# A change to a kernel

A Trainium2 kernel in raw Bass. Each change is traced through the code before it is run; then its result is given, and at the end why.

## The inputs

From the reference program:

~~~python
D_MODEL = 1024
BATCH = 1
SEQ = 256
DEPTH = 2
DEC_BATCH = 8
DEC_SEQ = 1
PAST_LEN = 2048
PAGE_SIZE = 128
S5_WIDTH = D_MODEL // 2
S5_GROUP = 16
S5_GROUPS = S5_WIDTH // S5_GROUP
S5_STATE = 64
GDN_HEAD_DIM = 128
GDN_WIDTH = D_MODEL // 2
GDN_HEADS = GDN_WIDTH // GDN_HEAD_DIM
GDN_CONV = 4
GDN_CHUNK = 64
QKV_WIDTH = 3 * GDN_WIDTH
D_FF = (7 * D_MODEL) // 2
N_EXPERTS = 8
TOP_K = 2
N_DENSE = (DEPTH + 1) // 2
N_MOE = DEPTH // 2
N_MOD = 6
NORM_EPS = 1e-6
L2_EPS = 1e-6
IN_SIZES = (S5_WIDTH, QKV_WIDTH, GDN_WIDTH, GDN_HEADS, GDN_HEADS, D_MODEL, D_MODEL)
IN_COLS = S5_WIDTH + QKV_WIDTH + GDN_WIDTH + 2 * GDN_HEADS + 2 * D_MODEL
kernel_name = 'hybrid_s5_gdn_adaln_moe_step'
~~~

The reference program's inputs, by name, type and shape:

~~~text
x_prompt: float32 [1, 256, 1024]
x_sample: float32 [8, 1, 1024]
c_prompt: float32 [1, 1024]
c_sample: float32 [8, 1024]
state_s5_re: float32 [2, 8, 32, 64]
state_s5_im: float32 [2, 8, 32, 64]
state_gdn: float32 [2, 8, 4, 128, 128]
state_conv: float32 [2, 8, 3, 1536]
g_mix: float32 [2, 1024]
g_ffn: float32 [2, 1024]
g_final: float32 [1024]
w_ada: float32 [2, 1024, 6144]
b_ada: float32 [2, 6144]
w_in: float32 [2, 1024, 4616]
s5_lambda_re: float32 [2, 32, 64]
s5_lambda_im: float32 [2, 32, 64]
s5_log_dt: float32 [2, 32]
s5_b_re: float32 [2, 32, 64, 16]
s5_b_im: float32 [2, 32, 64, 16]
s5_c_re: float32 [2, 32, 16, 64]
s5_c_im: float32 [2, 32, 16, 64]
s5_d: float32 [2, 512]
w_s5_glu: float32 [2, 512, 2048]
gdn_conv_w: float32 [2, 4, 1536]
gdn_a_log: float32 [2, 4]
gdn_dt_bias: float32 [2, 4]
gdn_norm_w: float32 [2, 128]
w_gdn_out: float32 [2, 512, 1024]
w_out: float32 [2, 1024, 1024]
w_ffn_gate_up: float32 [1, 1024, 7168]
w_ffn_down: float32 [1, 3584, 1024]
w_router: float32 [1, 1024, 8]
b_router: float32 [1, 8]
w_exp_gate_up: float32 [1, 8, 1024, 7168]
w_exp_down: float32 [1, 8, 3584, 1024]
~~~

## The kernel

This version passes the check below. Parts that the changes do not touch are left out, as marked.

~~~python
import math
from contextlib import ExitStack
import numpy as np
import concourse.bass as bass
from concourse import mybir
ALU = mybir.AluOpType
ACT = mybir.ActivationFunctionType
AX = mybir.AxisListType
F32 = mybir.dt.float32
F32R = mybir.dt.float32r
I32 = mybir.dt.int32
P = 128
D = 1024
SEQ = 256
NB = 8
N = SEQ + NB
KD = D // P
DEPTH = 2
S5W = D // 2
G5, C5, ST = 32, 16, 64
UT = S5W // P
JT = G5 * ST // P
HD = 128
NH = 4
QT = 3 * NH
TAPS = 4
HALF = SEQ // 2
NC = SEQ // HALF
# ... lines 29 to 35 stand in the diff
RING = 7
SPL = 4
ADA_T = 6 * D // P
ADA_S = KD * 2
# ... lines 40 to 51 left out
OUT_S, OUT_POOL = KD * NH // SLOT + KD, 5
UP_S, DOWN_S = 2 * FT * KD // SLOT, FT * KD // SLOT
FFN_S = UP_S + DOWN_S
MIX0_END = ADA_S * (2 + len(ADA_IN[0])) + MIX_S
# ... lines 56 to 62 stand in the diff
               ("lam_re", JT), ("lam_im", JT), ("log_dt", JT), ("a_log", NH), ("dt_bias", NH), ("g_final", KD),
               ("b_router", NE), ("quad", 4)):
    COLS[_n] = (_at, _w)
    _at += _w
NCOL = _at
MASKS = ["ident", "upper", "strict", "blk", "blkT", "lev0", "lev1", "lev2"]
BASE = 16
def trunk_program(nc, x_in, c_in, cols_in, masks_in, iota_in, sel_in, bpk_in, cpk_in, bt_in, s5s_in, gdn_in, conv_in,
                  wab_in, wr_in, w_in, y_out, s5_out, gdnp_out, gdns_out, conv_out):
    with ExitStack() as ctx:
        def sb(name, shape, dt=F32):
            return ctx.enter_context(nc.sbuf_tensor(name, shape, dt))
        sems = {}
        def sem(name):
            if name not in sems:
                sems[name] = ctx.enter_context(nc.semaphore(name))
            return sems[name]
        xT = sb("xT", [P, KD, N])
        hT = sb("hT", [P, KD, N])
# ... lines 82 to 85 left out
        ring = sb("ring", [P, RING, SLOT * P])
# ... lines 87 to 90 left out
        cols = sb("cols", [P, DEPTH, NCOL])
        masks = sb("masks", [P, len(MASKS), P])
        selw = sb("selw", [P, NE, NE])
# ... lines 94 to 96 left out
        whi = sb("whi", [P, SPL, SLOT * P], F32R)
        wlo = sb("wlo", [P, SPL, SLOT * P], F32R)
        s5s = sb("s5s", [P, DEPTH, JT, 2, NB])
        conv0 = sb("conv0", [P, DEPTH, QT, NB, 3])
        wab = sb("wab", [P, DEPTH, KD, 2 * NH])
        wr = sb("wr", [P, KD, NE])
# ... lines 103 to 124 left out
        ywt = sb("ywt", [P, 1])
        bank = [ctx.enter_context(nc.psum_tensor(f"bank{b}", [P, 512], F32)) for b in range(8)]
        where = lambda t: nc.lookup_mls(t).memorylocations[0].addr
        arena_at, slab_at = where(arena), where(slab)
        def over(name, shape, base, at, dt=F32R):
            return nc.alloc_sbuf_tensor_at(name, shape, dt, offset=base + 4 * at)
# ... lines 131 to 133 left out
        ident, upper, strict, blk, blkT = (masks[:, i, :] for i in range(5))
        def ar(at, *shape):
            n = int(np.prod(shape))
            v = arena[:, at:at + n]
            if len(shape) == 2:
                return v.rearrange("p (a b) -> p a b", b=shape[1])
            if len(shape) == 3:
                return v.rearrange("p (a b c) -> p a b c", b=shape[1], c=shape[2])
            return v
        B1 = 1024
# ... lines 144 to 161 left out
        s0 = ar(5 * B1, NH * NB, P)
# ... lines 163 to 176 left out
        mg, lg = over("mg", [P, KD, N], slab_at, NH * (3 + N) + 4), over("lg", [P, KD, N], where(hT), 0)
        upairs = ((where(bpk), 0, where(ckk), 0), (where(cpk), 0, where(bt), 0), (arena_at, 12 * B1, arena_at, 13 * B1))
        usplit = [(over(f"uhi{i}", [P, SLOT * P], a, b), over(f"ulo{i}", [P, SLOT * P], c, e))
                  for i, (a, b, c, e) in enumerate(upairs)]
# ... lines 181 to 191 stand in the diff
        dsel = over("dsel", [P, 3, PAIR], arena_at, at_e + 4 * CH + D + N)
        dw = ar(at_e + 4 * CH + D + N + 3 * PAIR, 3, CAP)
        iota = ar(at_e + 4 * CH + D + N + 3 * PAIR + 3 * CAP, PASSES * CAP)
# ... lines 195 to 218 left out
        def taken(eng, name):
# ... lines 220 to 225 stand in the diff
        stream = Stream()
        def weights(pe):
            r = stream.pos % RING
            if stream.blk == 0:
                pe.wait_ge(landed[r], 16 * (stream.pos // RING + 1))
# ... lines 231 to 235 left out
        def mm(pe, out, rhs, start, stop):
            first = stream.blk == 0
# ... lines 238 to 249 left out
        def takes(eng, ins, name):
# ... lines 251 to 273 stand in the diff
                body(e, e, e // 2, e, e % 2, None)
            body.finish(NE)
            eng.wait_ge(sem("cnt_done"), 1)
            most = eng.value_load(cnt[0:1, 0:1])
            with eng.If(most > CAP):
                with eng.Fori(1, PASSES) as a:
                    body.begin(a * (NE + 1), a * (NP + 1), a)
                    with eng.Fori(0, NP) as i:
                        for s in range(2):
                            body(a * NE + i * 2 + s, a * (NE + 1) + i * 2 + s, a * (NP + 1) + i, i * 2 + s, s, a)
# ... lines 284 to 293 stand in the diff
            for step, n in UNITS.items():
# ... lines 295 to 312 left out
        def _(pe):
# ... lines 314 to 321 left out
                        ins.then_inc(sem("spl_used"), SPL - 1)
# ... lines 323 to 747 left out
                        ins.then_inc(sem("spl_used"), 1)
                return ins
            def dense():
                drained()
                BODY = 4 * RING
                with pe.Fori(0, UP_S // BODY) as it:
                    for s in range(BODY):
                        f, half = s // 2, s % 2
                        pe.wait_ge(sem("lo_done"), it * BODY + (s + 1))
                        if half == 0:
                            pe.wait_ge(sem("act_done"), it * (BODY // 2) + f if f >= 2 else it * (BODY // 2 - 1 + f) + 1)
# ... lines 759 to 764 left out
                        if half:
                            ins.then_inc(sem("up_full"), 1)
                for m in range(KD):
                    if m >= 2:
                        pe.wait_ge(sem("down_taken"), m - 1)
                    for k in range(FT):
                        b = m * FT + k
                        s, i = UP_S + b // SLOT, b % SLOT
                        if i == 0:
                            pe.wait_ge(sem("lo_done"), s + 1)
                        if m == 0 and k % 2 == 0:
                            pe.wait_ge(sem("al_done"), k + 2)
                        ins = split_product(bank[4 + m % 2][:, 0:N], lambda t: t[:, s % SPL, i * P:(i + 1) * P],
                                            ahi[:, k, :], alo[:, k, :], k == 0, k == FT - 1, i == 0)
                    ins.then_inc(sem("down_full"), 1)
# ... lines 780 to 786 stand in the diff
                    pe.wait_ge(sem("h_act"), 2 * KD + k + 1)
# ... lines 788 to 810 left out
                        ins = pe.matmul(o, upper[0:m, 0:m], rt[0:m, g, :], start=g == 0, stop=True)
# ... lines 812 to 829 stand in the diff
                    pe.wait_ge(sem("down_taken"), g * KD + (KD + m - 1))
                    pe.matmul(bank[4 + m % 2][:, 0:N], yh[:, m * P:(m + 1) * P], dcT[:, :], start=True, stop=False)
                    pe.matmul(bank[4 + m % 2][:, 0:N], yl[:, m * P:(m + 1) * P], dcT[:, :],
# ... lines 833 to 843 stand in the diff
                                pe.wait_ge(sem("ye_done"), g * 2 + m // 4 + 1)
# ... lines 845 to 855 left out
                            ins.then_inc(sem("smp_full"), 1)
# ... lines 857 to 896 stand in the diff
                        pe.wait_ge(sem("dw_done"), g * 3 + 3)
                        pe.wait_ge(sem("down_taken"), g * KD + 2 * KD - 1)
                        for t in range(3):
# ... lines 900 to 923 stand in the diff
            mixer(1)
# ... lines 925 to 932 left out
        def _(sp):
            def segment(n0, n1, before, gone, each):
                def load(n, at=None):
                    sp.dma_start(ring[:, n % RING, :], w_in[n if at is None else at]).then_inc(landed[n % RING], 16)
# ... lines 937 to 944 left out
                for n in range(n0 + RING * (whole + 1), n1):
                    sp.wait_ge(sem(gone), each + n - n0 - RING + 1)
                    load(n)
            def mixer_slot(l, n0, n1):
                def wait(n):
                    if n == n1 - 1:
                        filled(sp, ("wo", l, KD - 1))
                    else:
                        sp.wait_ge(used, (MIX0_END - 1) * l + n - n0 + 1)
                return wait
            first = ADA_S + RING
            for n in range(first):
                if n >= RING:
                    sp.wait_ge(used, n - RING + 1)
                sp.dma_start(ring[:, n % RING, :], w_in[n]).then_inc(landed[n % RING], 16)
            sp.dma_start(cpk[:, :, :, :], cpk_in[0]).then_inc(sem("c5_in"), 16)
# ... lines 961 to 970 stand in the diff
            m1 = mixer_slot(1, FFN0_END, MIX1_END)
            for n in range(MIX1_END, MIX1_END + RING):
                m1(n - RING)
# ... lines 974 to 982 stand in the diff
            sp.wait_ge(sem("cnt_done"), 1)
            most = sp.value_load(cnt[0:1, 0:1])
            with sp.If(most > CAP):
# ... lines 986 to 988 left out
            for k in range(0, KD, 2):
                sp.wait_ge(sem("y_done"), k + 2)
                sp.dma_start(y_out[:, k:k + 2, :], hT[:, k:k + 2, :]).then_inc(sem("y_out"), 16)
            sp.wait_ge(sem("y_out"), 16 * KD // 2)
        @block.scalar
        def _(act):
            act.dma_start(cT[:, :, :], c_in).then_inc(ld["c"], 16)
            act.dma_start(cols[:, :, :], cols_in).then_inc(ld["cols"], 16)
            act.dma_start(xT[:, :, :], x_in).then_inc(ld["x"], 16)
# ... lines 998 to 1043 left out
            def mixer(l):
# ... lines 1045 to 1054 left out
                for m in range(UT + S5_STEPS):
# ... lines 1056 to 1066 left out
                    if UT <= m < UT + QT:
                        taken(act, name)
                        act.activation(cv[:, m - UT, 0:SEQ], raw[:, m - UT, 0:SEQ], ACT.Copy,
                                       scale=col(l, "conv_w", m - UT, 1)).then_inc(sem("tap_done"), 1)
                    if m == UT:
                        act.wait_ge(sem("tab_half"), l + 1)
                        act.activation(sinT[:, :, 1, 0:HALF // 2], sinT[:, :, 0, 0:HALF // 2], ACT.Copy,
                                       scale=-1.0).then_inc(sem("tab_done"), 1)
# ... lines 1075 to 1202 left out
            def high(r, land, m, count):
                act.wait_ge(landed[r], land)
                act.wait_ge(sem("spl_used"), count)
                act.activation(whi[:, m % SPL, :], ring[:, r, :], ACT.Copy).then_inc(sem("hi_done"), 1)
# ... lines 1207 to 1224 left out
            def dense_tile(it, f):
                act.wait_ge(sem("up_full"), it * (BODY // 2) + (f + 1))
                act.wait_ge(sem("act_done"), it * (BODY // 2) + (f + 1))
                act.activation(sg[:, f % 2, :], bank[2 * (f % 2)][:, 0:N], ACT.Silu).then_inc(sem("silu_done"), 1)
                act.wait_ge(sem("act_done"), it * (BODY // 2) + (f + 2))
                act.activation(ahi[:, bass.ds(it * (BODY // 2) + f, 1), :], sg[:, f % 2:f % 2 + 1, :],
                               ACT.Copy).then_inc(sem("ah_done"), 1)
# ... lines 1232 to 1243 left out
            root_next()
# ... lines 1245 to 1254 stand in the diff
            act.activation(ini[:, 1:2], ones[:, 0:1], ACT.Exp)
            shift(1, 24, 2)
            act.wait_ge(sem("pad_done"), 1)
            for g in range(3):
                m = P if g < 2 else NB
                for half in range(2):
                    name = ("ht", g, half)
                    ps = filled(act, name)
                    gives(act.activation(hth[0:m, g, 512 * half:512 * half + 512], ps[0:m, :], ACT.Copy), name)
# ... lines 1264 to 1282 stand in the diff
                    self.rows(g)
                def spilled(self):
                    act.wait_ge(sem("x_spill"), (KD + 2) * (PASSES - 1))
# ... lines 1286 to 1309 stand in the diff
            root(5)
        @block.vector
        def _(v):
# ... lines 1313 to 1489 left out
            def s5_samples(l):
# ... lines 1491 to 1497 stand in the diff
                A = [bc(c_(i).rearrange("p (u a) -> p u a", a=4)[:, :, :, None], W) for i in (12, 13, 16, 17)]
                sr, si = quads(s5s[:, l, :, 0, :]), quads(s5s[:, l, :, 1, :])
# ... lines 1500 to 1553 left out
            def conv_samples(l):
                W = [P, QT, NB]
                wv = lambda t: bc(col(l, "conv_w", QT * t, QT)[:, :, None], W)
# ... lines 1557 to 1563 stand in the diff
                    tt(e, src, wv(t), ALU.mult)
# ... lines 1565 to 1805 left out
            def mixer(l):
# ... lines 1807 to 1863 left out
                for m in range(KD):
                    name = ("go", l, m)
                    takes(v, v.tensor_tensor(hT[:, m, :], gates[:, KD + m, :], filled(v, name)[:, 0:N], ALU.mult), name)
                    v.tensor_tensor(hT[:, m, :], hT[:, m, :], gates[:, m, :], ALU.add).then_inc(sem("merged"), 1)
# ... lines 1868 to 1874 left out
                for m in range(KD):
                    residual(lambda m: (filled(v, ("wo", l, m)), lambda ins: gives(ins, ("wo", l, m))), 16, "x_mix",
# ... lines 1877 to 1884 stand in the diff
                    e = tmp[:, 0, 0:NB]
# ... lines 1886 to 1897 left out
            def route():
# ... lines 1899 to 1901 left out
                for g in range(3):
# ... lines 1903 to 1909 stand in the diff
                tt(before, other, mine, ALU.is_gt)
                tt(same, other, mine, ALU.is_equal)
                tt(same, same, bc(selw[:, None, :, :], W), ALU.mult)
# ... lines 1913 to 1916 left out
                v.tensor_tensor(rtx[:, 6:9, :], lg, bc(rtx[:, 9, 0:3, None], [P, 3, NE]),
                                ALU.subtract).then_inc(sem("sel_done"), 1)
# ... lines 1919 to 1945 left out
            class Experts:
# ... lines 1947 to 1954 left out
                def choose(self, e, a):
                    for t in range(3):
                        m = P if t < 2 else NB
                        for s in range(2):
                            p1 = pick[0:m, 0, t, bass.ds(e + s, 1)]
# ... lines 1960 to 1973 stand in the diff
                    v.tensor_tensor(acc[:, m, :], acc[:, m, :], bank[4 + m % 2][:, 0:N],
                                    ALU.add).then_inc(sem("down_taken"), 1)
                def begin(self, g, pg, a):
                    if a is not None:
# ... lines 1978 to 1988 stand in the diff
                def end(self, g, a):
# ... lines 1990 to 1992 left out
                    v.wait_ge(sem("down_taken"), g * KD + 2 * KD)
# ... lines 1994 to 2003 left out
                def onto(self, k, src):
                    return v.scalar_tensor_tensor(xT[:, k, 0:SEQ], src, mods[:, 1, 40 + k, 0:1], xT[:, k, 0:SEQ],
                                                  ALU.mult, ALU.add)
                def early(self, k):
                    if k == 0:
                        xs, e, gate = self.samples()
                        d(v.tensor_tensor(e, acc[:, :, SEQ:N], gate, ALU.mult))
                        d(v.tensor_tensor(xs, xs, e, ALU.add))
                    d(self.onto(k, acc[:, k, 0:SEQ]))
                def finish(self, g):
# ... lines 2014 to 2018 left out
                    for k in range(KD):
                        v.wait_ge(sem("down_full"), g * KD + (KD + k + 1))
                        self.onto(k, bank[LAST[k]][:, 0:SEQ]).then_inc(sem("x_ffn"), 1)
                    v.wait_ge(sem("x_ffn"), 2 * KD)
                    v.tensor_copy(ini[:, 3:4], e[:, 0, 0:1]).then_inc(sem("down_taken"), KD)
                def spilled(self):
# ... lines 2025 to 2060 stand in the diff
            def low(m, count):
                v.wait_ge(sem("hi_done"), count)
                v.tensor_tensor(wlo[:, m % SPL, :], ring[:, (low.base + m) % RING, :], whi[:, m % SPL, :].bitcast(F32),
                                ALU.subtract).then_inc(sem("lo_done"), 1)
            low.base = MIX0_END
            def hidden_low(k):
                v.wait_ge(sem("hh_done"), k + 2)
                v.wait_ge(sem("h_scaled"), KD + k + 1)
                v.scalar_tensor_tensor(hl[:, k, 0:SEQ], hT[:, k, 0:SEQ], mods[:, 0, 24 + k, 0:1],
                                       hh[:, k, 0:SEQ].bitcast(F32), ALU.add, ALU.subtract).then_inc(sem("hl_done"), 1)
            def hidden(k):
                if k == 0:
                    v.wait_ge(sem("hh_done"), 1)
                    v.tensor_tensor(hl[:, :, SEQ:N], hT[:, :, SEQ:N], hh[:, :, SEQ:N].bitcast(F32),
                                    ALU.subtract).then_inc(sem("hl_done"), 1)
                else:
                    hidden_low(k - 1)
            v.tensor_copy(ini[:, 2:3], rstd[:, 0:1]).then_inc(sem("act_done"), 1)
# ... lines 2079 to 2085 left out
                v.wait_ge(sem("silu_done"), it * (BODY // 2) + (f + 1))
                v.tensor_tensor(sg[:, f % 2, :], sg[:, f % 2, :], bank[2 * (f % 2) + 1][:, 0:N],
                                ALU.mult).then_inc(sem("act_done"), 1)
# ... lines 2089 to 2100 left out
                return bank[4 + m % 2], lambda ins: ins.then_inc(sem("down_taken"), 1)
            done = 0
            for s in range(UP_S + LAG, FFN_S):
# ... lines 2104 to 2116 left out
                if s == UP_S + 24:
                    s5_gain_imag(1)
                while done < KD and (FT * (done + 1) - 1) // SLOT + SPL <= s - UP_S:
# ... lines 2120 to 2126 stand in the diff
            rounds_of(v, Experts())
            v.wait_ge(sem("end_full"), 1)
            d(mean_root(bank[4], 4, D))
# ... lines 2130 to 2136 left out
        def _(pool):
            def p(ins):
                then(pool, ins, "p")
# ... lines 2140 to 2168 left out
            def layer(l):
# ... lines 2170 to 2205 left out
                for h in range(NH):
# ... lines 2207 to 2209 left out
                    part, eg = s0[:, NB * h:NB * h + NB, :], rowb[:, 0, NB * h:NB * h + NB, None]
# ... lines 2211 to 2215 left out
                pool.dma_start(gdns_out[l], s0).then_inc(sem("gs_out"), 16)
                pool.wait_ge(sem("gs_out"), 16 * (l + 1))
            def out_low(l, i):
                pool.wait_ge(sem("ohi_done"), OUT_S * l + i + 1)
                hi, lo = gsplit[i % len(gsplit)]
                pool.tensor_tensor(lo[:, :], ring[:, out_at(l, i) % RING, :], hi[:, :].bitcast(F32),
                                   ALU.subtract).then_inc(sem("olo_pool"), 1)
# ... lines 2223 to 2226 left out
            p(pool.memset(pick[:, :, :, :], -1.0))
# ... lines 2228 to 2233 stand in the diff
                pool.wait_ge(sem(n), 32)
def _blocks(w):
    K, M = w.shape
    return w.reshape(K // P, P, M // P, P).transpose(2, 0, 1, 3)
def _slots(blocks):
    n = blocks.shape[0]
    return blocks.reshape(n // SLOT, SLOT, P, P).transpose(0, 2, 1, 3).reshape(n // SLOT, P, SLOT * P)
def _flat(tiles):
    return tiles.reshape(-1, P, P)
def _pairs(w):
    b = _blocks(w)
    h = b.shape[0] // 2
    return _flat(np.stack([b[:h], b[h:]], axis=1))
# ... lines 2247 to 2249 left out
def _const():
# ... lines 2251 to 2258 left out
    masks = np.stack([m[n] for n in MASKS], axis=1).astype(np.float32)
    iota = np.broadcast_to(np.arange(PASSES * CAP, dtype=np.float32), (P, PASSES * CAP)).copy()
    sel = np.broadcast_to((np.arange(NE)[None, :] < np.arange(NE)[:, None]).astype(np.float32), (P, NE, NE)).copy()
    return masks, iota, sel
def layouts(i):
    L = range(DEPTH)
    x = np.concatenate([i["x_prompt"][0], i["x_sample"][:, 0]], axis=0)
    c = np.concatenate([i["c_prompt"], i["c_sample"]], axis=0)
    masks, iota, sel = _const()
    feat = lambda v: v.reshape(-1, P).T
    row = lambda v: np.broadcast_to(v[None, :], (P, v.shape[0]))
    cols = []
    for l in L:
        dt = np.repeat(i["s5_log_dt"][l], ST)
        parts = dict(g_mix=feat(i["g_mix"][l]), g_ffn=feat(i["g_ffn"][l]), b_ada=feat(i["b_ada"][l]),
# ... lines 2274 to 2278 left out
        cols.append(np.concatenate([parts[n] for n in COLS], axis=1))
    cols = np.stack(cols, axis=1)
# ... lines 2281 to 2283 left out
    for part, (bn, cn) in enumerate((("s5_b_re", "s5_c_re"), ("s5_b_im", "s5_c_im"))):
# ... lines 2285 to 2296 left out
    wab = np.stack([i["w_in"][l][:, ab:ab + 2 * NH].reshape(KD, P, 2 * NH).transpose(1, 0, 2) for l in L], axis=1)
    wr = i["w_router"][0].reshape(KD, P, NE).transpose(1, 0, 2)
# ... lines 2299 to 2301 left out
    parts = [ada(0, 0)]
    for l in L:
# ... lines 2304 to 2313 left out
        for step, n in UNITS.items():
            m = LATE.get(step, 0)
            parts += [fills[k:k + n], late[at:at + m]]
            k, at = k + n, at + m
        parts += [_slots(_flat(_blocks(i["w_gdn_out"][l]))), _slots(_flat(_blocks(i["w_out"][l])))]
# ... lines 2319 to 2326 stand in the diff
                conv=conv, wab=wab, wr=wr, w=w)
# ... lines 2328 to 2350 left out
~~~

## The check

Each version is built for the chip and then run in the instruction-level simulator with its race detector on. The run must end, and the outputs must be finite and agree with the reference within bounds. A version can fail by a data race, a semaphore race, a deadlock, NaN or inf, wrong values, a read of memory that it has not written, or a refusal by the build. The simulator fills memory that was never written with NaN and refuses most reads of bytes that still belong to an earlier tile.

## Change 1, to the kernel above

~~~diff
--- before.py
+++ after.py
@@ -29,7 +29,7 @@
 FF = 7 * D // 2
 FT = FF // P
 NE = 8
-CAP = 128
+CAP = 96
 PASSES = -(-N // CAP)
 EPS = 1e-6
 SLOT = 8
@@ -56,7 +56,11 @@
 FFN0_END = MIX0_END + FFN_S
 MIX1_END = FFN0_END + ADA_S * (1 + len(ADA_IN[1])) + MIX_S
 CH = 512
-NCH = FF // CH
+BAT = 4
+NCH = FT // BAT
+ERING = 12
+CT = P // 32
+YP = 2
 COLS = {}
 _at = 0
 for _n, _w in (("g_mix", KD), ("g_ffn", KD), ("b_ada", ADA_T), ("s5_d", UT), ("conv_w", TAPS * QT), ("gdn_w", 1),
@@ -181,11 +185,12 @@
         hth, htl = over("hth", [P, 3, D], slab_at, 0), over("htl", [P, 3, D], where(bpk), 0)
         acc = cv[:, 0:KD, :]
         PAIR = 2 * CAP
-        gh, gl = over("gh", [P, KD, PAIR], where(hT), 0), over("gl", [P, KD, PAIR], arena_at, 0)
-        eh, el = over("eh", [P, FT, CAP], arena_at, 2 * B1), over("el", [P, FT, CAP], arena_at, 2 * B1 + FT * CAP)
-        at_e = 2 * B1 + 2 * FT * CAP
-        erow = ar(at_e, 2, CH)
-        srow = ar(at_e + 2 * CH, 2, CH)
+        gx = over("gx", [P, KD, PAIR], where(hT), 0, F32)
+        ea = ar(2 * B1, FT, CAP)
+        at_e = 2 * B1 + FT * CAP
+        srow = ar(at_e, 2, BAT, CAP)
+        ys = ar(at_e + 2 * BAT * CAP, KD, CAP)
+        ring2 = over("ring2", [P, ERING - RING, SLOT * P], where(whi), 0, F32)
         yh = over("yh", [P, D], arena_at, at_e + 4 * CH)
         yl = over("yl", [P, D], slab_at, QT * (3 + N) + KD * N + 4)
         dcT = over("dcT", [P, N], arena_at, at_e + 4 * CH + D)
@@ -220,6 +225,7 @@
             b, _, n = group[name]
             eng.wait_ge(free[b], n)
         landed = [sem(f"landed{r}") for r in range(RING)]
+        landed2 = [sem(f"landed2_{r}") for r in range(ERING - RING)]
         used = sem("slots_used")
         class Stream:
             pos, blk, owed = 0, 0, False
@@ -251,23 +257,25 @@
             gives(ins, name)
             b, _, n = group[name]
             eng.wait_ge(free[b], n)
-        LOADS = ("x", "c", "cols", "masks", "iota", "sel", "s5s", "conv0", "wab", "wr")
+        LOADS = ("x", "c", "cols", "masks", "iota", "route", "states", "wab")
         for b in range(8):
             sem(f"full{b}")
         ld = {n: sem(f"in_{n}") for n in LOADS}
         block = ctx.enter_context(nc.Block())
         WARM = {("ffn", 0): 11, ("mix", 1): 7, ("ffn", 1): 12}
-        TURN = 6
         LAG = SPL - 1
-        ROWS = 2
-        COMBINE = range(3, 11)
-        DCT = 11
+        BACK = 1
+        ROWS = 3
+        COMBINE = range(4, 12)
+        DCT = 12
         LAST = (0, 1, 2, 3, 5, 6, 7, 0)
         EARLY = range(24, 24 + 4 * KD, 4)
         GATHER = range(UP_S + 6, UP_S + 14, 2)
         NP = NE // 2
         def both(b):
-            return b[:, :].rearrange("p (a b) -> p a b", b=PAIR)
+            return b[:, 0:2 * PAIR].rearrange("p (a b) -> p a b", b=PAIR)
+        def four(b):
+            return b[:, 0:BAT * CAP].rearrange("p (a b) -> p a b", b=CAP)
         def rounds_of(eng, body):
             body.begin(0, 0, None)
             for e in range(NE):
@@ -284,10 +292,20 @@
                     body.end(a * (NE + 1) + NE, a)
                 body.spilled()
         ADAS = [(0, 0)] + ADA_IN[0] + [ADA_LATE[0]] + ADA_IN[1] + [ADA_LATE[1]]
-        def silu_after(m):
-            return [c for c in range(NCH) if m == KD * (c + 1) + SPL - 1]
-        def turned_after(m):
-            return [c for c in range(NCH) if m == KD * (c + 1) + TURN + SPL]
+        def batch_after(m):
+            return [c for c in range(NCH) if m == 2 * BAT * (c + 1)]
+        def half_down_after(m):
+            return [p for p in range(KD // YP) if m == UP_S + FT * YP // SLOT * (p + 1)]
+        def place(m):
+            p = m % ERING
+            return ring[:, (MIX1_END + p) % RING, :] if p < RING else ring2[:, p - RING, :]
+        def place_sem(m):
+            p = m % ERING
+            return landed[(MIX1_END + p) % RING] if p < RING else landed2[p - RING]
+        def place_count(q, m):
+            p = m % ERING
+            before = len([n for n in range(MIX1_END) if n % RING == (MIX1_END + p) % RING]) if p < RING else 0
+            return q * (16 * FFN_S // ERING) + 16 * (before + m // ERING + 1)
         Y_AFTER = [7, 11, 15]
         def unit_at(l, u):
             at, k = (FFN0_END if l else ADA_S) + UT + S5_STEPS + ADA_S * len(ADA_IN[l]), 0
@@ -780,7 +798,7 @@
                 pe.wait_ge(sem("down_taken"), KD)
                 stream.pos += FFN_S
             def experts_setup():
-                pe.wait_ge(ld["wr"], 16)
+                pe.wait_ge(ld["route"], 32)
                 pe.wait_ge(sem("h_smp"), 4)
                 ps = [open_bank(pe, ("rl", g)) for g in range(3)]
                 for k in range(KD):
@@ -812,18 +830,22 @@
                 close(ins, ("rank",))
                 drained()
             class Experts:
-                def gather(self, i, pg, sets=2):
+                def gather(self, i, pg):
                     if i == 0:
                         pe.wait_ge(sem("dsel_done"), pg * 1 + 1)
-                    if i >= sets:
-                        pe.wait_ge(sem("gh_done"), pg * 4 + (i - sets + 1))
-                        pe.wait_ge(sem("gl_done"), pg * 4 + (i - sets + 1))
                     for m in (2 * i, 2 * i + 1):
-                        for part, src in enumerate((hth, htl)):
-                            for t in range(3):
-                                ins = pe.matmul(bank[2 * (i % sets) + part][:, PAIR * (m % 2):PAIR * (m % 2) + PAIR],
-                                                src[:, t, m * P:(m + 1) * P], dsel[:, t, :], start=t == 0, stop=t == 2)
+                        for t in range(3):
+                            for src in (hth, htl):
+                                ins = pe.matmul(bank[i][:, PAIR * (m % 2):PAIR * (m % 2) + PAIR],
+                                                src[:, t, m * P:(m + 1) * P], dsel[:, t, :], start=t == 0 and src is hth,
+                                                stop=t == 2 and src is htl)
                     ins.then_inc(sem("gather_full"), 1)
+                def turn(self, q, p):
+                    pe.wait_ge(sem("e_ys"), q * (KD // YP) + p + 1)
+                    for m in range(YP * p, YP * p + YP):
+                        ins = pe.transpose(bank[4 + m // 4][0:CAP, P * (m % 4):P * (m % 4) + P], ys[:, m, :], ident)
+                    if YP * (p + 1) % 4 == 0:
+                        ins.then_inc(sem("ye_full"), 1)
                 def combine(self, m, g):
                     if m == 0:
                         pe.wait_ge(sem("ye_done"), g * 2 + 2)
@@ -833,11 +855,12 @@
                               start=False, stop=True).then_inc(sem("down_full"), 1)
                 def begin(self, g, pg, a):
                     for i in range(4):
-                        self.gather(i, pg, 3 if a is None else 2)
+                        self.gather(i, pg)
                 def end(self, g, a):
                     for m in range(KD):
                         self.combine(m, g)
                 def finish(self, g):
+                    self.turn(NE - 1, KD // YP - 1)
                     for t, (n0, n1) in enumerate(((SEQ, N), (0, SEQ))):
                         for m in range(KD):
                             if t == 0 and m % 4 == 0:
@@ -857,40 +880,31 @@
                 def spilled(self):
                     pass
                 def __call__(self, q, g, pg, e, sub, a):
-                    expert(self, q, g, pg, sub)
-            def expert(self, q, g, pg, sub):
-                base = FFN_S
+                    expert(self, q, g, pg, sub, a)
+            def expert(self, q, g, pg, sub, a):
+                def emptied(c):
+                    if a is not None or q or c >= 2:
+                        pe.wait_ge(sem("act_done"), q * NCH + (FT + 1 + max(c - 1, 0)))
+                def product(out, w, b, x, first, last):
+                    for j in range(CT):
+                        ins = pe.matmul(out[32 * j:32 * j + 32, :], w[:, b * P + 32 * j:b * P + 32 * j + 32], x,
+                                        start=first, stop=last)
+                    return ins
                 if sub == 0:
-                    pe.wait_ge(sem("gh_done"), pg * 4 + 4)
-                    pe.wait_ge(sem("gl_done"), pg * 4 + 4)
+                    pe.wait_ge(sem("gx_done"), pg * 4 + 4)
                 mine = slice(CAP * sub, CAP * sub + CAP)
-                def turn(c):
-                    pe.wait_ge(sem("act_done"), q * NCH + (FT + 1 + c + 1))
-                    if c == 0:
-                        pe.wait_ge(sem("dcT_done"), q * 1 + 1)
-                    if c >= 2:
-                        pe.wait_ge(sem("turned_done"), q * NCH + (c - 1))
-                    for t in range(CH // P):
-                        ins = pe.transpose(bank[4 + c % 2][:, CAP * t:CAP * t + CAP], erow[0:CAP, c % 2, t * P:(t + 1) * P],
-                                           ident[0:CAP, 0:CAP])
-                    ins.then_inc(sem("turned_full"), 1)
                 for s in range(UP_S):
-                    c, k = s // KD, s % KD
-                    pe.wait_ge(sem("lo_done"), q * FFN_S + (base + s + 1))
-                    if k == 0 and c >= 2:
-                        pe.wait_ge(sem("act_done"), q * NCH + (FT + 1 + c - 1))
-                    w = [t[:, s % SPL, :] for t in (whi, wlo)]
-                    o = [bank[2 * (c % 2) + half][0:CAP, :] for half in range(2)]
-                    for n, (x, part) in enumerate(((gh, 0), (gh, 1), (gl, 0))):
-                        for half in range(2):
-                            ins = pe.matmul(o[half], x[:, k, mine], w[part][:, CH * half:CH * half + CH],
-                                            start=k == 0 and n == 0, stop=k == KD - 1 and n == 2)
-                            if n == 0 and half == 0:
-                                ins.then_inc(sem("spl_used"), 1)
-                    if k == KD - 1:
-                        ins.then_inc(sem("up_full"), 1)
-                    if k == TURN and c:
-                        turn(c - 1)
+                    f, half = s // 2, s % 2
+                    c = f // BAT
+                    pe.wait_ge(place_sem(s), place_count(q, s))
+                    if s % (2 * BAT) == 0:
+                        emptied(c)
+                    o = bank[2 * (c % 2) + half][:, CAP * (f % BAT):CAP * (f % BAT) + CAP]
+                    for k in range(KD):
+                        ins = product(o, place(s), k, gx[:, k, mine], k == 0, k == KD - 1)
+                    ins.then_inc(sem("e_used"), 1)
+                    if a is None and s == BACK and not (q == 0):
+                        self.turn(q - 1, KD // YP - 1)
                     if s in COMBINE:
                         self.combine(s - COMBINE[0], g)
                     if s == DCT:
@@ -900,24 +914,28 @@
                             m = P if t < 2 else NB
                             ins = pe.transpose(bank[4][0:CAP, P * t:P * t + m], dw[0:m, t, :], ident[0:m, 0:m])
                         ins.then_inc(sem("dcT_full"), 1)
-                for s in range(DOWN_S):
-                    m = UP_S + s
-                    pe.wait_ge(sem("lo_done"), q * FFN_S + (base + m + 1))
-                    if s % (CH // P) == 0:
-                        pe.wait_ge(sem("turned_done"), q * NCH + (s // (CH // P) + 1))
-                    w = [t[:, m % SPL, :] for t in (whi, wlo)]
-                    for n, (x, part) in enumerate(((eh, 0), (eh, 1), (el, 0))):
-                        for half in range(2):
-                            ins = pe.matmul(bank[6 + half][0:CAP, :], x[:, s, :], w[part][:, CH * half:CH * half + CH],
-                                            start=s == 0 and n == 0, stop=s == FT - 1 and n == 2)
-                            if n == 0 and half == 0:
-                                ins.then_inc(sem("spl_used"), 1)
-                            if s == FT - 1 and n == 2:
-                                ins.then_inc(sem("ye_full"), 1)
-                    if s == TURN:
-                        turn(NCH - 1)
-                    if sub and UP_S + s in GATHER:
-                        self.gather(GATHER.index(UP_S + s), pg + 1)
+                if a is not None or q:
+                    pe.wait_ge(sem("e_ys"), q * (KD // YP))
+                for m in range(KD):
+                    for k in range(FT):
+                        b = m * FT + k
+                        s, i = UP_S + b // SLOT, b % SLOT
+                        if i == 0:
+                            pe.wait_ge(place_sem(s), place_count(q, s))
+                        if m == 0 and k % BAT == 0:
+                            pe.wait_ge(sem("act_done"), q * NCH + (FT + 1 + k // BAT + 1))
+                        ins = product(bank[6 + m // 4][:, CAP * (m % 4):CAP * (m % 4) + CAP], place(s), i, ea[:, k, :],
+                                      k == 0, k == FT - 1)
+                        if i == SLOT - 1:
+                            ins.then_inc(sem("e_used"), 1)
+                            for p in half_down_after(s - BACK):
+                                if p == 0:
+                                    pe.wait_ge(sem("dcT_done"), q * 1 + 1)
+                                self.turn(q, p)
+                            if sub and s in GATHER:
+                                self.gather(GATHER.index(s), pg + 1)
+                if a is not None:
+                    self.turn(q, KD // YP - 1)
             mixer(0)
             rms(("ffn", 0))
             dense()
@@ -961,10 +979,10 @@
             sp.dma_start(bt[:, :, :, :], bt_in[0]).then_inc(sem("bt_in"), 16)
             sp.dma_start(bpk[:, :, :, :], bpk_in[0]).then_inc(sem("b_in"), 16)
             sp.dma_start(wab[:, :, :, :], wab_in).then_inc(ld["wab"], 16)
-            sp.dma_start(s5s[:, :, :, :, :], s5s_in).then_inc(ld["s5s"], 16)
-            sp.dma_start(conv0[:, :, :, :, :], conv_in).then_inc(ld["conv0"], 16)
-            sp.dma_start(selw[:, :, :], sel_in).then_inc(ld["sel"], 16)
-            sp.dma_start(wr[:, :, :], wr_in).then_inc(ld["wr"], 16)
+            sp.dma_start(s5s[:, :, :, :, :], s5s_in).then_inc(ld["states"], 16)
+            sp.dma_start(conv0[:, :, :, :, :], conv_in).then_inc(ld["states"], 16)
+            sp.dma_start(selw[:, :, :], sel_in).then_inc(ld["route"], 16)
+            sp.dma_start(wr[:, :, :], wr_in).then_inc(ld["route"], 16)
             segment(first, MIX0_END, lambda n: sp.wait_ge(used, n + 1), "slots_used", first)
             segment(MIX0_END, FFN0_END, mixer_slot(0, 0, MIX0_END), "lo_done", 0)
             segment(FFN0_END, MIX1_END, lambda n: sp.wait_ge(sem("lo_done"), n - MIX0_END + 1), "slots_used", MIX0_END - 1)
@@ -974,9 +992,9 @@
                 sp.dma_start(ring[:, n % RING, :], w_in[n]).then_inc(landed[n % RING], 16)
             def expert_weights(q, e, s0, s1):
                 for s in range(s0, s1):
-                    sp.wait_ge(sem("lo_done"), q * FFN_S + (FFN_S + s - RING + 1))
-                    r = (MIX1_END + s) % RING
-                    sp.dma_start(ring[:, r, :], w_in[e * FFN_S + (MIX1_END + s)]).then_inc(landed[r], 16)
+                    if not (s0 and s < ERING):
+                        sp.wait_ge(sem("e_used"), q * FFN_S + (s - ERING + 1))
+                    sp.dma_start(place(s), w_in[e * FFN_S + (MIX1_END + s)]).then_inc(place_sem(s), 16)
             expert_weights(0, 0, RING, FFN_S)
             for e in range(1, NE):
                 expert_weights(e, e, 0, FFN_S)
@@ -1245,10 +1263,6 @@
             for k in range(KD):
                 act.wait_ge(sem("x_mix"), KD + k + 1)
                 act.activation(xsq[:, k, :], xT[:, k, :], ACT.Square).then_inc(sem("sq_done"), 1)
-                if k >= KD - LAG:
-                    s = k - (KD - LAG)
-                    n = MIX1_END + s
-                    high(n % RING, 16 * (n // RING + 1), s, FFN_S + s + 1)
             act.wait_ge(sem("gs_out"), 32)
             act.dma_start(iota, iota_in).then_inc(ld["iota"], 16)
             root(4)
@@ -1264,19 +1278,18 @@
             act.wait_ge(sem("sel_done"), 1)
             act.activation(rtx[:, 6:9, :], rtx[:, 6:9, :], ACT.Exp).then_inc(sem("rexp_done"), 1)
             class Experts:
-                def gathered(self, i, pg, sets=2):
+                def gathered(self, i, pg):
                     act.wait_ge(sem("gather_full"), pg * 4 + (i + 1))
-                    act.activation(gh[:, 2 * i:2 * i + 2, :], both(bank[2 * (i % sets)]),
-                                   ACT.Copy).then_inc(sem("gh_done"), 1)
+                    act.activation(gx[:, 2 * i:2 * i + 2, :], both(bank[i]), ACT.Copy).then_inc(sem("gx_done"), 1)
                 def rows(self, g):
                     act.wait_ge(sem("ywt_done"), g + 1)
                     for half in range(2):
                         act.wait_ge(sem("ye_full"), g * 2 + (half + 1))
-                        act.activation(yh[:, 512 * half:512 * half + 512], bank[6 + half][:, :], ACT.Copy,
-                                       scale=ywt[:, 0:1]).then_inc(sem("yh_done"), 1)
+                        act.activation(yh[0:CAP, 512 * half:512 * half + 512], bank[4 + half][0:CAP, :], ACT.Copy,
+                                       scale=ywt[0:CAP, 0:1]).then_inc(sem("yh_done"), 1)
                 def begin(self, g, pg, a):
                     for i in range(4):
-                        self.gathered(i, pg, 3 if a is None else 2)
+                        self.gathered(i, pg)
                 def end(self, g, a):
                     self.rows(g)
                 def finish(self, g):
@@ -1286,24 +1299,21 @@
                 def __call__(self, q, g, pg, e, sub, a):
                     expert(self, q, g, pg, e, sub, a)
             def expert(self, q, g, pg, e, sub, a):
-                for m in range(FFN_S):
-                    n = MIX1_END + m
-                    if not (a is None and e == 0 and m < LAG):
-                        high(n % RING, q * (16 * FFN_S // RING) + 16 * (n // RING + 1), m, q * FFN_S + (FFN_S + m + 1))
-                    for c in silu_after(m):
-                        act.wait_ge(sem("up_full"), q * NCH + (FT + c + 1))
-                        act.wait_ge(sem("act_done"), q * NCH + (FT + 1 + c - 1))
-                        act.activation(srow[0:CAP, c % 2, :], bank[2 * (c % 2)][0:CAP, :],
-                                       ACT.Silu).then_inc(sem("silu_done"), 1)
-                    for c in turned_after(m):
-                        act.wait_ge(sem("turned_full"), q * NCH + (c + 1))
-                        act.activation(eh[:, 4 * c:4 * c + 4, :],
-                                       bank[4 + c % 2][:, 0:4 * CAP].rearrange("p (a b) -> p a b", b=CAP),
-                                       ACT.Copy).then_inc(sem("eh_done"), 1)
+                for m in range(FFN_S + 1):
+                    for c in batch_after(m):
+                        act.wait_ge(sem("e_used"), q * FFN_S + m)
+                        if not (a is None and q == 0 and c < 2):
+                            act.wait_ge(sem("act_done"), q * NCH + (FT + 1 + c - 1))
+                        act.activation(srow[:, c % 2, :, :], four(bank[2 * (c % 2)]), ACT.Silu).then_inc(sem("silu_done"), 1)
+                    for p in half_down_after(m):
+                        act.wait_ge(sem("e_used"), q * FFN_S + m)
+                        act.activation(ys[:, YP * p:YP * p + YP, :],
+                                       bank[6 + p // 2][:, YP * CAP * (p % 2):YP * CAP * (p % 2) + YP * CAP]
+                                       .rearrange("p (a b) -> p a b", b=CAP), ACT.Copy).then_inc(sem("e_ys"), 1)
                     if m == ROWS:
                         self.rows(g)
-                    if sub and m - LAG in GATHER:
-                        self.gathered(GATHER.index(m - LAG), pg + 1)
+                    if sub and m - 1 in GATHER:
+                        self.gathered(GATHER.index(m - 1), pg + 1)
             rounds_of(act, Experts())
             root_next()
             squares("x_ffn", KD)
@@ -1491,7 +1501,7 @@
                 name = ("bus", l)
                 ps = filled(v, name)[:, 0:2 * JT * NB].rearrange("p (u c a b) -> p u c a b", c=2, a=4, b=NB)
                 if l == 0:
-                    v.wait_ge(ld["s5s"], 16)
+                    v.wait_ge(ld["states"], 32)
                 W = [P, UT, 4, NB]
                 quads = lambda t: t.rearrange("p (u a) b -> p u a b", a=4)
                 a, b, e = (sx[:, i, :].rearrange("p (u a b) -> p u a b", a=4, b=NB) for i in range(3))
@@ -1557,7 +1567,7 @@
                 o = cv[:, :, SEQ:N]
                 e = sx[:, 0, 0:QT * NB].rearrange("p (i b) -> p i b", b=NB)
                 if l == 0:
-                    v.wait_ge(ld["conv0"], 16)
+                    v.wait_ge(ld["states"], 32)
                 tt(o, conv0[:, l, :, :, 0], wv(0), ALU.mult)
                 for t in range(1, TAPS):
                     src = conv0[:, l, :, :, t] if t < 3 else raw[:, :, 3 + SEQ:3 + N]
@@ -1877,8 +1887,6 @@
                              mods[:, l], [m])
                     if 1 <= m <= 3:
                         out_low(8 + m)
-                    if l and m >= KD - LAG:
-                        low(m - (KD - LAG), FFN_S + m - (KD - LAG) + 1)
             def residual(src, at, done, mod, tiles=range(KD)):
                 for m in tiles:
                     ps, mark = src(m)
@@ -1903,7 +1911,7 @@
                     m = P if g < 2 else NB
                     name = ("rl", g)
                     takes(v, v.tensor_tensor(lg[0:m, g], filled(v, name)[0:m, 0:NE], br[0:m], ALU.add), name)
-                v.wait_ge(ld["sel"], 16)
+                v.wait_ge(ld["route"], 32)
                 W = [P, 3, NE, NE]
                 before, same = ar(at_e, 3, NE, NE), ar(at_e + CH, 3, NE, NE)
                 mine, other = bc(lg[:, :, :, None], W), bc(lg[:, :, None, :], W)
@@ -1960,14 +1968,11 @@
                             ins = v.tensor_scalar(dsel[0:m, t, CAP * s:CAP * s + CAP], self.columns(m, a), p1, None,
                                                   ALU.is_equal)
                     ins.then_inc(sem("dsel_done"), 1)
-                def gathered(self, i, pg, sets=2):
-                    v.wait_ge(sem("gather_full"), pg * 4 + (i + 1))
-                    v.tensor_copy(gl[:, 2 * i:2 * i + 2, :], both(bank[2 * (i % sets) + 1])).then_inc(sem("gl_done"), 1)
                 def rows(self, g):
                     for half in range(2):
                         i = slice(512 * half, 512 * half + 512)
                         v.wait_ge(sem("yh_done"), g * 2 + (half + 1))
-                        v.scalar_tensor_tensor(yl[:, i], bank[6 + half][:, :], ywt[:, 0:1], yh[:, i].bitcast(F32),
+                        v.scalar_tensor_tensor(yl[0:CAP, i], bank[4 + half][0:CAP, :], ywt[0:CAP, 0:1], yh[0:CAP, i].bitcast(F32),
                                                ALU.mult, ALU.subtract).then_inc(sem("ye_done"), 1)
                 def add(self, m, g):
                     v.wait_ge(sem("down_full"), g * KD + (KD + m + 1))
@@ -1978,11 +1983,9 @@
                         v.memset(acc, 0.0).then_inc(sem("acc_zero"), 1)
                         v.wait_ge(sem("acc_zero"), a)
                     self.choose(0, a)
-                    for i in range(4):
-                        self.gathered(i, pg, 3 if a is None else 2)
                     v.memset(ywt[:, :], 0.0).then_inc(sem("ywt_done"), 1)
                     for half in range(2):
-                        v.memset(bank[6 + half][0:CAP, :], 0.0).then_inc(sem("ye_full"), 1)
+                        v.memset(bank[4 + half][0:CAP, :], 0.0).then_inc(sem("ye_full"), 1)
                     if a is None:
                         route_weights()
                     self.weigh(0, a)
@@ -2025,36 +2028,26 @@
                     pass
                 def __call__(self, q, g, pg, e, sub, a):
                     expert(self, q, g, pg, e, sub, a)
-            four = lambda b: b[:, 0:4 * CAP].rearrange("p (a b) -> p a b", b=CAP)
             def expert(self, q, g, pg, e, sub, a):
                 for m in range(FFN_S):
-                    if not (a is None and e == 0 and m < LAG):
-                        low(m, q * FFN_S + (FFN_S + m + 1))
-                    for c in silu_after(m):
+                    for c in batch_after(m):
                         v.wait_ge(sem("silu_done"), q * NCH + (FT + c + 1))
-                        v.tensor_tensor(erow[0:CAP, c % 2, :], srow[0:CAP, c % 2, :], bank[2 * (c % 2) + 1][0:CAP, :],
+                        v.tensor_tensor(ea[:, BAT * c:BAT * c + BAT, :], srow[:, c % 2, :, :], four(bank[2 * (c % 2) + 1]),
                                         ALU.mult).then_inc(sem("act_done"), 1)
-                    for c in turned_after(m):
-                        v.wait_ge(sem("eh_done"), q * NCH + (c + 1))
-                        i = slice(4 * c, 4 * c + 4)
-                        v.tensor_tensor(el[:, i, :], four(bank[4 + c % 2]), eh[:, i, :].bitcast(F32),
-                                        ALU.subtract).then_inc(sem("turned_done"), 1)
                     if m == ROWS + 1:
                         self.rows(g)
-                    if m == DCT + LAG:
+                    if m == DCT + 1:
                         v.wait_ge(sem("dcT_full"), q * 1 + 1)
-                        v.tensor_reduce(ywt[:, 0:1], bank[4][:, 0:N], AX.X, ALU.max).then_inc(sem("ywt_done"), 1)
-                        v.tensor_scalar(dcT[:, :], bank[4][:, 0:N], 0.0, None, ALU.is_gt).then_inc(sem("dcT_done"), 1)
-                    if m - LAG in COMBINE:
-                        self.add(m - LAG - COMBINE[0], g)
+                        v.tensor_reduce(ywt[0:CAP, 0:1], bank[4][0:CAP, 0:N], AX.X, ALU.max).then_inc(sem("ywt_done"), 1)
+                        v.tensor_scalar(dcT[0:CAP, :], bank[4][0:CAP, 0:N], 0.0, None, ALU.is_gt).then_inc(sem("dcT_done"), 1)
+                    if m - 1 in COMBINE:
+                        self.add(m - 1 - COMBINE[0], g)
                     if a is None and e == NE - 1 and m in EARLY:
                         self.early(EARLY.index(m))
                     if m == UP_S:
                         self.weigh(e + 1, a)
                         if sub:
                             self.choose(e + 1, a)
-                    if sub and m - LAG in GATHER:
-                        self.gathered(GATHER.index(m - LAG), pg + 1)
             v.memset(ones[:, :], 1.0).then_inc(sem("ones_done"), 1)
             v.wait_ge(ld["masks"], 16)
             mixer(0)
@@ -2120,7 +2113,6 @@
                     residual(down, 40, "x_ffn", mods[:, 0], [done])
                     done += 1
             residual(down, 40, "x_ffn", mods[:, 0], range(done, KD))
-            low.base = MIX1_END
             mixer(1)
             norm(1, "ffn", "g_ffn", 24)
             route()
@@ -2228,6 +2220,8 @@
             p(pool.memset(hth[:, 2, :].bitcast(F32), 0.0))
             p(pool.memset(htl[:, 2, :].bitcast(F32), 0.0))
             p(pool.memset(dcT[:, :].bitcast(F32), 0.0))
+            p(pool.memset(yh[:, :].bitcast(F32), 0.0))
+            p(pool.memset(yl[:, :].bitcast(F32), 0.0))
             p(pool.memset(dsel[:, 2, :].bitcast(F32), 0.0))
             pool.memset(acc, 0.0).then_inc(sem("pad_done"), 1)
             for n in ("cv_out", "s5_out", "sp_out"):
@@ -2319,8 +2313,7 @@
         if l == 0:
             parts += [_slots(_pairs(i["w_ffn_gate_up"][0])), _slots(_flat(_blocks(i["w_ffn_down"][0])))]
     for e in range(NE):
-        parts += [i["w_exp_gate_up"][0, e].reshape(KD, P, 2, NCH, CH).transpose(3, 0, 1, 2, 4).reshape(UP_S, P, 2 * CH),
-                  i["w_exp_down"][0, e].reshape(DOWN_S, P, D)]
+        parts += [_slots(_pairs(i["w_exp_gate_up"][0, e])), _slots(_flat(_blocks(i["w_exp_down"][0, e])))]
     w = np.concatenate(parts, axis=0)
     c = np.concatenate([_fm(c), np.zeros((P, KD, 32 - c.shape[0]), np.float32)], axis=2)
     return dict(x=_fm(x), c=c, cols=cols, masks=masks, iota=iota, sel=sel, bpk=bpk, cpk=cpk, bt=bt, s5s=s5, gdn=gdn,
~~~

### Trace

1. The hunks in order.
- Constants: `CAP` 96, so `PASSES` is 3. `BAT`=4, `NCH`=28/4=7, `ERING`=12, `CT`=4, `YP`=2.
- Buffers: `gx` over `hT`; `ea`, `srow`, `ys` in the arena, moving `yh`, `dcT`, `dsel`, `dw`, `iota`; `ring2` over `whi`.
- Semaphores and helpers: `landed2`, merged loads `route` and `states`, `batch_after`, `half_down_after`, `place*`.
- PE: gather into banks 0-3, `turn` into banks 4/5, fp32 products in 32-column tiles, down product in banks 6/7.
- SP: expert loads wait on `e_used`.
- ACT: `gx`, silu per batch, `ys` copies, rows from banks 4/5.
- DVE: `ea` product, memsets moved to banks 4/5, `low` and `gathered` removed.
- Pool: `yh`, `yl` zeroed. Host: expert weights packed as pairs and blocks.

2. Sizes. `UP_S`=56, `DOWN_S`=28, `FFN_S`=84. `gx` is 8*192=1536 words inside `hT`'s 2112. `ea` takes arena words 2048..4736, so `at_e`=4736. `srow` has 768 words and `ys` 768, ending at `at_e`+1536, below `yh` at `at_e`+2048=6784. Then `dcT` 7808, `dsel` 8072, `dw` 8648, `iota` 8936..9224. `s0` spans 5120..9216, so `iota` now meets it. The DMA follows `act.wait_ge(sem("gs_out"), 32)`, after both state stores, which closes that overlap. Other arena tenants and the waits in front of the pool memsets are left out.

3. Weight ring. `ring2` needs 20 KiB: all 16 KiB of `whi` and 4 KiB beyond, where `wlo` is allocated next. Can slots 7..11, loaded without an `e_used` wait, overwrite live splits? SP has already passed `filled(sp, ("wo", l, KD - 1))` for layer 1, which follows the dense work on PE. The expert code no longer uses `whi`. Closed.

4. Ring counts. Slot 12 waits `e_used`>=1, so slot 0 is consumed. Slot 83 waits 72, so slot 71 is consumed. For q=1, s=0 waits 84-11=73: slot 72 is consumed, and 72%12=0 is the same place. `place_count` adds 16*84/12=112 per expert, seven loads per place. Slots 0..6 land in `ring[(MIX1_END+p)%7]`, matching the earlier prefetch. Each place has its own semaphore and one load in flight. Merged `states` and `route` waits take the full 32. Closed.

5. Gather. For each m, six matmuls accumulate in 192 columns; two m's fill 384 columns of `bank[i]`. The start of the second m clears bits only, after the first group is complete. ACT reads after both. Mid-kernel gathers fall at s=62,64,66,68; PE has passed `act_done` for c=6 at b=24 (s=59), so banks 0-3 are read out. `gx` is rewritten only after `gather_full`, behind all up products on PE. `gx_done` pg*4+4 guards the next pair. Closed.

6. Up phase. q=0,c=0 relies on `gx_done`; c=2 waits `act_done` 30, the product of c=0; c=6 waits 34. For q=1,c=0 the wait is 36=29+7. ACT's own wait before c=0 of q=1 is only 35, although `srow[0]` was last read for c=6 with `act_done` 36. Is that a hole? ACT first waits `e_used` 84+8, and PE reached slot 0 only after `act_done` 36. Closed. ACT reads bank 0 or 2 and DVE bank 1 or 3 after silu, while PE fills the other pair. `ea` has one PSUM input, legal.

7. Column tiles. `out[32*j:32*j+32]` starts at 0,32,64,96 with 96 moving columns, in fp32. Each start clears its own quadrant of the bank, and the groups in each quadrant run one after another. The Trainium skill's TensorE page says matmuls complete in program order, so the increment on the j=3 matmul covers the others. Closed.

8. Banks 4/5. `turn(q,0)` waits `dcT_done`, which follows DVE's last combine read and its bank 4 read. p=1 and p=3 raise `ye_full`. p=3 comes at s=1 of the next expert, or in `finish`, or after the dynamic expert. `ye_full` gains 2+16=18 per pass, matching g*2. `combine(0)` waits `ye_done` g*2+2. The DCT transposes wait `down_taken` g*8+15, the release of m=6 in bank 4. The sequence of waits at s=1, ROWS=3, COMBINE=4 makes no cycle: `e_ys` for p=3 comes at ACT's m=84 of the previous expert.

9. Rows 96..127. `yh`, `yl` and `dcT` are contracted over 128 partitions while engines write 96. The pool memsets provide the remaining rows, through `pad_done`. Finite, closed. The initial memsets of banks 4/5 no longer follow a DVE wait on `gather_full`; the readers of `ht` and the bank assignment are partly left out, so nothing is concluded.

10. Banks 6/7. `half_down_after` fires at m=63,70,77,84. For p=0 ACT waits `e_used` 63: slots 0..62 are consumed, b=0..55, hence m=0 and m=1 are complete. Then ACT reads `bank[6 + p // 2][:, YP * CAP * (p % 2):...]`, bank 6 columns 0..191. What does PE do next? b=56 is m=2,k=0, s=63: it waits only for `place_sem(s)` and writes `bank[6 + m // 4][:, CAP * (m % 4):...]`, bank 6 columns 192..287, on all four quadrants.

11. Does anything hold PE there? `e_ys` is waited once before the down loop, for earlier experts (q*4), and in `self.turn(q, p)`. `turn(q,0)` runs at `half_down_after(s - BACK)`, s=64, at i=7: b=71. By then PE has issued b=56..71, sixteen k steps of m=2 into bank 6, with no order against ACT's read. The same happens with p=2: ACT reads bank 7 columns 0..191 (m=4,5) while PE writes m=6 into bank 7. p=1 and p=3 read a bank that PE has finished for this expert.

12. The bytes are disjoint, so a byte view is clean and the values would agree. The Trainium skill's PSUM page, however, says two engines on one bank and quadrant at once collide even at disjoint columns, and that guarding must go by bank. ACT starts on precisely the increment after which PE proceeds into that bank, so overlap is expected whenever slot 63 has landed.

13. Weighing. Counts, ring reuse and layouts close; the unseen arena tenants stay open. The one unordered pair in the printed lines is ACT's `ys` copy for p=0 against PE's m=2 product in bank 6, met in the first expert, and p=2 against m=6 in bank 7. It should be reported as a PSUM bank conflict if the detector works by bank; otherwise the version would probably pass. The forecast is a data race.

Verdict before the run: it fails with a data race (chance of passing: 42 in 100).

### Result

The version failed with a data race.

~~~text
PsumBankConflict: PSUM bank conflict (core 0): Activation READ(bank6) and the earlier PE WRITE(bank6) both use PSUM bank 6, partitions 0-31, and nothing orders them: the earlier instruction is PE instruction #7469 and engine Activation is only synchronized with PE instructions through #7460.
Prior Instruction I-8040 :  PE Matmult out=[dt.float32@bank6_set+192:[[512, 32], [1, 96]]] in=[dt.float32@arena_set+2240:[[14784, 128], [1, 96]], dt.float32@ring_set+1280:[[7168, 128], [1, 32]]] start_tensor_calc=False stop_tensor_calc=False tile_size=(128, 32) tile_position=(0, 0) 
Current Instruction I-38673 : ACT Activation wait:S[e_used]>=63 out=[dt.float32@arena_set+5504:[[14784, 128], [1, 192]]] in=[dt.float32@bank6_set:[[512, 128], [1, 192]], 0, 1, 0] func=ActivationFunctionType.Copy  update:S[e_ys]++1
~~~

## Trying a fix

Steps 10 to 12 found it: the `e_used` 63 read takes `bank6` columns 0..191, while the PE write, instruction 7469 at offset 192, is m=2. Successive pairs need different banks, with reuse ordered by the existing `e_ys` waits; alternating banks also mends p=2 against m=6.

~~~diff
--- before.py
+++ after.py
@@ -925,5 +925,5 @@
                         if m == 0 and k % BAT == 0:
                             pe.wait_ge(sem("act_done"), q * NCH + (FT + 1 + k // BAT + 1))
-                        ins = product(bank[6 + m // 4][:, CAP * (m % 4):CAP * (m % 4) + CAP], place(s), i, ea[:, k, :],
+                        ins = product(bank[6 + m // YP % 2][:, CAP * (m % 4):CAP * (m % 4) + CAP], place(s), i, ea[:, k, :],
                                       k == 0, k == FT - 1)
                         if i == SLOT - 1:
@@ -1309,5 +1309,5 @@
                         act.wait_ge(sem("e_used"), q * FFN_S + m)
                         act.activation(ys[:, YP * p:YP * p + YP, :],
-                                       bank[6 + p // 2][:, YP * CAP * (p % 2):YP * CAP * (p % 2) + YP * CAP]
+                                       bank[6 + p % 2][:, YP * CAP * (p % 2):YP * CAP * (p % 2) + YP * CAP]
                                        .rearrange("p (a b) -> p a b", b=CAP), ACT.Copy).then_inc(sem("e_ys"), 1)
                     if m == ROWS:
~~~

While ACT copies one pair, PE writes the other bank. Bank 6 is reused at b=112, after `turn(q, 0)` at b=71 waited for p=0's copy; bank 7 at b=168, after `turn(q, 1)` at b=127. The next expert waits for all four copies. Columns, counts and space stay the same. Left-out arena tenants and the final sample products could hide a second fault, so a pass is likely but not certain. Chance of passing: 77 in 100.

The patched version failed with a data race.

~~~text
RaceCondition: Single-core race (core 0)
READ(slab) without proper synchronization with prior op WRITE(slab) which is DVE instruction #1411, but this READ is only synchronized with DVE instructions through #1410.
Prior Instruction I-42223 : DVE TensorTensor wait:S[down_full]>=72 out=[dt.float32@slab_set+5052:[[6372, 128], [1, 264]]] in=[dt.float32@slab_set+5052:[[6372, 128], [1, 264]], dt.float32@bank5_set:[[512, 128], [1, 264]]] op=AluOpType.add  update:S[down_taken]++1
Current Instruction I-42231 : DVE TensorTensor out=[dt.float32@tmp_set:[[528, 128], [1, 64]]] in=[dt.float32@slab_set+3460:[[6372, 128], [264, 8], [1, 8]], dt.float32@mods_set+793:[[864, 128], [9, 8], [1, 8]]] op=AluOpType.mult  update:S[v]++1
~~~

### A second try, on top of the first

The first fault is gone: no bank 6 conflict is reported, and a race it hid now shows. The prior write is `add(7, 7)`, DVE instruction 1411, whose `down_full` wait is 7*8+16=72; the current read is `samples` in `early(0)`, multiplying `acc[:, :, SEQ:N]` by `gate` over all eight tiles. Between them DVE waits on `dcT_full`, but PE raised that after `down_taken` 7*8+15=71, which reaches only instruction 1410, the add of m=6. The `silu_done` waits follow PE and bring no later count. Change 1 removed `low` with its `hi_done` waits, which likely carried the order. The repair must wait for the eighth add. `early` runs only for e=7, so the count is NE*KD+KD=72, and a wait before its first read covers every later `onto` as well.

~~~diff
--- before.py
+++ after.py
@@ -2010,4 +2010,5 @@
                 def early(self, k):
                     if k == 0:
+                        v.wait_ge(sem("down_taken"), NE * KD + KD)
                         xs, e, gate = self.samples()
                         d(v.tensor_tensor(e, acc[:, :, SEQ:N], gate, ALU.mult))
~~~

`add(7, 7)` raises `down_taken` to 72 at DVE's m=12, twelve slots before `early(0)` at m=24, so the wait orders the completed write and cannot block on later work; `end` uses the same kind of wait. No count or buffer changes. The risk is another order lost with `low`, above all in the partly left-out `finish` and the final norm. Most expert work has already run cleanly, so a pass is likely. Chance of passing: 77 in 100.

The patched version passed the check.

The run confirms the patched version in the simulator; it was not run on a chip. The bank edit and the `down_taken` wait cure the two races. PE's down loop gains no wait, and DVE gains one, on its own earlier add; no part of the change is given up. The second try guessed, with "likely", what `low` had carried; the printed lines bear it out. The `down_taken` wait was tested only together with the bank edit.

## Why change 1 failed

The rule is from the Trainium skill's PSUM page: two engines on one bank and quadrant must be ordered, even at disjoint columns. Before the change, banks 6 and 7 each held one half of the row output for the whole down loop. They were read only after `ye_full`, raised at the last k step.

The second rule: DVE's program order alone does not order its read after its own write; a wait that follows from that write, or an explicit drain, must come between them. Before the change the chain was printed: DVE raised `lo_done` after the add, PE waited for it and raised `spl_used`, ACT waited for that and raised `hi_done`, and DVE waited for that before `early`. Change 1 removed all four links from the expert code. The `act_done` counts that remain reach only c=0 by m=24, and the product of c=0 comes before the add.

A chip would be harmed by the first fault (not run): the PSUM page measures such pairs, when they overlap, as `PSUM_COLLISION` with wrong reads. For the second fault the run shows only that the detector asks for a wait: other DVE instructions lie between the add at m=12 and the read at m=24, and nothing printed shows that a chip would read stale bytes there.

The trace in hindsight. The forecast of a data race was right. Steps 10 and 11 decided it, and the message settles step 13's doubt whether the detector works by bank. The p=2 case (`e_used` 77, b=168, bank 7) recounts as the same fault, not reported by the run. The patched version removes both by alternating banks. It relies on the `e_ys` waits already in `turn` and before the down loop.

Step 13 went too far in calling this the one unordered pair in the printed lines, and in expecting a version without it to pass. DVE's `early(0)` at m=24 of the last expert reads what DVE's own `add` wrote at m=12. The first failing run stopped before that pair; the run of the first try reported it. Step 1 lists the removal of `low`, but no step asks which orders went with it.

Step 2 left arena tenants open and step 9 left the readers of `ht` open, both on left-out lines. The patched version keeps those placements and memsets and ran clean in the simulator, which settles nothing about a chip.

To carry over. When a change packs several accumulation groups into one PSUM bank and another engine copies out part of it on a progress count, check which bank the producer writes right after that count. If it is the same bank and a shared quadrant, disjoint columns are not enough: order the two accesses with a wait, or put the next group in another bank. When a change deletes a handshake, list the other pairs that its waits ordered, same-engine ones included.
